# Two-block modulated token trunk: convolution with attention, then pooled gated mixing

A Trainium2 kernel in Tile, and a series of changes to it. Each change is traced through the code, then its result is given.

Most matrix products run on `T` from operands that `split` divides into a high part copied by `A` and a low part subtracted by `V` or `G`, three matmuls to each step. `Q` issues the printed transfers, and the small tags `raw`, `t`, `hi`, `lo`, `dh`, `dl` and `acc` pass two or three slots along. Under `tc.manual_schedule()` each engine takes its work in code order, and `Clock` decides that order: `later(k, fn)` places a piece of work k calls of `tick` further on. The second block computes eight `u` tiles, forms window means from them in `pool_chain`, mixes them in `pool_mix` and gates the result. Its output product is taken for row tile 0 directly and for four pairs of row tiles through seven block products each.

## The inputs

The reference program's inputs, by name, type and shape:

~~~text
x_prompt: float32 [1, 128, 1024]
x_sample: float32 [1, 1024, 1024]
cache_k: float32 [1, 1, 128, 2, 64]
cache_v: float32 [1, 1, 128, 2, 64]
c: float32 [1, 1024]
c_ctx: float32 [1024]
ada_w_e: float32 [1, 1024, 3072]
ada_b_e: float32 [1, 3072]
norm_g_e: float32 [1, 1024]
w_in_e: float32 [1, 1024, 3328]
conv_w: float32 [1, 3, 512]
conv_b: float32 [1, 512]
q_norm_g: float32 [1, 64]
k_norm_g: float32 [1, 64]
sink: float32 [1, 8]
w_out_e: float32 [1, 1024, 1024]
ada_w_o: float32 [1, 1024, 3072]
ada_b_o: float32 [1, 3072]
norm_g_o: float32 [1, 1024]
w_in_o: float32 [1, 1024, 2048]
pool_w: float32 [1, 4, 256, 256]
pool_scale: float32 [1, 1024]
w_out_o: float32 [1, 1024, 1024]
~~~

## The kernel

This version passes the check below. Parts that the changes do not touch are left out, as marked.

~~~python
from contextlib import ExitStack
import numpy as np
import concourse.bass as bass
import concourse.tile as tile
from concourse import mybir
from concourse._compat import with_exitstack
F32 = mybir.dt.float32
F32R = mybir.dt.float32r
AF = mybir.ActivationFunctionType
ALU = mybir.AluOpType
AX = mybir.AxisListType
PSUM = bass.MemoryType.PSUM
DRAM = bass.MemoryType.DRAM
P = 128
D = 1024
KT = D // P
NT = 9
CH = 384
NCH = 3
TOK = NT * P
NB = 8
EPS = 1e-6
NEG = -1e30
R_BE, R_GE, R_BO, R_GO, R_CW, R_CB, R_PS, R_END = 0, 24, 32, 56, 64, 76, 80, 88
U0, U1, UW = 8, 152, 1184
def f32(ap):
    return ap.bitcast(F32)
class Clock:
    def __init__(self):
        self.t, self.q, self.every = 0, {}, []
    def later(self, k, fn):
        self.q.setdefault(self.t + k, []).append(fn)
    def at(self, t, fn):
        self.q.setdefault(t, []).append(fn)
    def tick(self):
        self.t += 1
        for fn in self.q.pop(self.t, ()):
            fn()
        for fn in self.every:
            fn(self.t)
    def drain(self):
        while self.q:
            self.tick()
@with_exitstack
def trunk(ctx, tc, i, o):
    nc = tc.nc
    ctx.enter_context(tc.manual_schedule())
    S = ctx.enter_context(tc.tile_pool(name="S", bufs=1))
    ps = ctx.enter_context(tc.tile_pool(name="ps", bufs=1, space=PSUM))
    dram = ctx.enter_context(tc.tile_pool(name="dram", bufs=1, space=DRAM))
    V, A, T, G, Q = nc.vector, nc.scalar, nc.tensor, nc.gpsimd, nc.sync
    ck = Clock()
    later, tick = ck.later, ck.tick
    def acc(n=512):
        return ps.tile([P, n], F32, tag="acc", bufs=2, name="acc")
    def ptr(shape, dt=F32):
        return ps.tile(shape, dt, tag="tr", bufs=3, name="tr")
    def psc(n=512):
        return ps.tile([P, n], F32, tag="sc", bufs=2, name="sc")
    def po():
        return ps.tile([P, 512], F32, tag="o", bufs=1, name="po")
    def tt():
        return S.tile([P, 1024], F32, tag="t", bufs=2, name="t")
    def raw():
        return S.tile([P, 1024], F32, tag="raw", bufs=2, name="raw")
    def half_tile():
        return S.tile([P, 512], F32, tag="sg", bufs=2, name="sg")
    def wide():
        return S.tile([P, TOK], F32, tag="wide", bufs=1, name="wide")
    def split(hi, lo, src, eng=V):
        A.copy(hi, src)
        eng.tensor_tensor(out=lo, in0=src, in1=f32(hi), op=ALU.subtract)
    ident = S.tile([P, P], F32, name="ident")
    identr = S.tile([P, P], F32R, name="identr")
    ones2 = S.tile([P, 2], F32, name="ones2")
    onesr = S.tile([P, 2], F32R, name="onesr")
    mask = S.tile([P, 768], F32, name="mask")
    Lp = tc.tile_pool(name="L0", bufs=1, side="left")
    L = Lp.__enter__()
    rows = L.tile([P, P], F32, name="rows")
    crow = L.tile([16, P], F32, name="crow")
    colT = S.tile([P, R_END], F32, name="colT")
    bp1 = L.tile([P, 8], F32, name="bp1")
    gains = S.tile([P, 2, 64], F32, name="gains")
    sinkb = S.tile([P, 8], F32, name="sinkb")
    nsink = S.tile([P, 8], F32, name="nsink")
    epsc = S.tile([P, 1], F32, name="epsc")
    sc2 = S.tile([P, 2, KT], F32, name="sc2")
    c4 = L.tile([P, KT, 4], F32R, name="c4")
    ss = S.tile([P, 16], F32, name="ss")
    rstd = S.tile([P, 16], F32, name="rstd")
    sh_e = L.tile([P, KT, 2], F32, name="sh_e")
    s1_e = L.tile([P, KT, 2], F32, name="s1_e")
    sh_o = S.tile([P, KT, 2], F32, name="sh_o")
    s1_o = S.tile([P, KT, 2], F32, name="s1_o")
    V.memset(epsc, EPS)
    V.memset(ones2, 1.0)
    V.tensor_copy(onesr, ones2)
    def load_rows(dst, r0, src):
        Q.dma_start(out=dst[r0:r0 + src.shape[0], :], in_=src)
    def vec(name):
        return i[name].rearrange("a (k p) -> (a k) p", p=P)
# ... lines 103 to 106 left out
    def x_rows(src_p, src_s, t):
        return src_p if t == 0 else src_s[(t - 1) * P:t * P, :]
    def rsqrt(r, sq, scale, n, eng=G):
        m = S.tile([P, 10], F32, tag="nm_", bufs=2, name="nm_")[:, :n]
        eng.tensor_scalar(out=m, in0=sq, scalar1=scale, scalar2=EPS, op0=ALU.mult, op1=ALU.add)
        A.activation(r, sq, AF.Sqrt, scale=scale, bias=epsc)
        V.reciprocal(out=r, in_=r)
        eng.tensor_tensor(out=m, in0=m, in1=r, op=ALU.mult)
        eng.tensor_tensor(out=m, in0=m, in1=r, op=ALU.mult)
        eng.tensor_scalar(out=m, in0=m, scalar1=-0.5, scalar2=1.5, op0=ALU.mult, op1=ALU.add)
        eng.tensor_tensor(out=r, in0=r, in1=m, op=ALU.mult)
    def preload(fn):
        A.activation(ss[:, 15:16], epsc, fn)
    class Stream:
        def __init__(self, srcs, eng=G):
            self.eng = eng
            self.srcs, self.n_f, self.n_s, self.raws, self.w = srcs, 0, 0, {}, {}
            self.limit = len(srcs)
        def fetch(self, upto):
            while self.n_f < min(upto, self.limit):
                r = raw()
                src = self.srcs[self.n_f]
                v = r.rearrange("p (a b) -> p a b", a=src.shape[1])
                Q.dma_start(out=v, in_=src)
                self.raws[self.n_f] = v
                self.n_f += 1
        def split(self, upto, pieces=1, home=None, eng=None):
            while self.n_s < min(upto, self.limit):
                self.fetch(self.n_s + 1)
                r = self.raws.pop(self.n_s)
                pool, th, tl, bufs = home or (S, "hi", "lo", 2)
                wh = pool.tile(list(r.shape), F32R, tag=th, bufs=bufs, name="wh")
                wl = pool.tile(list(r.shape), F32R, tag=tl, bufs=bufs, name="wl")
                n = KT // pieces
                for k in range(0, KT, n):
                    split(wh[:, k:k + n], wl[:, k:k + n], r[:, k:k + n], eng or self.eng)
                self.w[self.n_s] = (wh, wl)
                self.n_s += 1
                self.fetch(self.n_s + 2)
        def start(self, k):
            self.split(k + 1)
            return self.w.pop(k)
    def wsrc(w, c0, n=P):
        return w[:, c0:c0 + n].rearrange("(k p) c -> p k c", p=P)
    def mm3(p, kt, lh, ll, rh, rl, first, last):
        T.matmul(p, lh, rh, start=first, stop=False)
        T.matmul(p, lh, rl, start=False, stop=False)
        T.matmul(p, ll, rh, start=False, stop=last)
    def zchunk(w, c, hh, hl, done):
        wh, wl = w
        p = acc(CH)
        sl = slice(c * CH, (c + 1) * CH)
        for kt in range(KT):
            mm3(p, kt, wh[:, kt, :], wl[:, kt, :], hh[:, kt, sl], hl[:, kt, sl], kt == 0, kt == KT - 1)
            if kt == KT - 1:
                later(2, lambda: done(c, p))
            if kt % 2 == 1:
                tick()
    def ztile(st, job, hh, hl, done, chunks=range(NCH)):
        w = st.start(job)
        later(3, lambda: st.split(job + 2))
        for c in chunks:
            zchunk(w, c, hh, hl, done)
    win = i["w_in_e"][0]
    C_BG, C_CG, C_XS, C_GA, C_Q, C_GB = 0, 512, 1024, 1536, 2048, 2816
# ... lines 172 to 175 left out
    X0 = S.tile([P, 4, 1024], F32, tag="y", bufs=2, name="X0")
    X1 = S.tile([P, 4, 1024], F32, tag="y", bufs=2, name="X1")
    X8 = tt()
    xt = [X0[:, k] for k in range(4)] + [X1[:, k] for k in range(4)] + [X8]
    hh = S.tile([P, KT, TOK], F32R, tag="hh", bufs=1, name="hh")
    hl = S.tile([P, KT, TOK], F32R, tag="hl", bufs=1, name="hl")
    wae = i["ada_w_e"][0]
    araw = {}
    def ada_load(kt):
        araw[kt] = L.tile([P, 2 * D], F32, tag="ar", bufs=3, name="ar")
        Q.dma_start(out=araw[kt], in_=wae[kt * P:(kt + 1) * P, 0:2 * D])
    def x_load(c):
        for t in range(3 * c, 3 * c + 3):
            Q.dma_start(out=xt[t], in_=x_rows(xp_dram, xs_dram, t))
    small = [(R_BE, vec("ada_b_e")), (R_GE, vec("norm_g_e")), (R_BO, vec("ada_b_o")), (R_GO, vec("norm_g_o")),
             (R_CW, i["conv_w"].rearrange("a w (k p) -> (a w k) p", p=P)), (R_CB, vec("conv_b")), (R_PS, vec("pool_scale"))]
    def small_load():
        if small:
            load_rows(rows, *small.pop(0))
# ... lines 195 to 207 left out
    def small_cols():
        pr = po()
        T.transpose(pr[:, :R_END], rows[:R_END, :], ident[:R_END, :R_END])
        V.tensor_copy(colT, pr[:, :R_END])
        V.tensor_scalar(out=bp1, in0=colT[:, R_BE + 8:R_BE + 16], scalar1=1.0, scalar2=None, op0=ALU.add)
    junk = tt()
    def square(t):
        A.activation(junk, xt[t], AF.Square, accum_out=ss[:, t:t + 1])
    def inv_rms(c, eng=G):
        t0 = 3 * c
        rsqrt(rstd[:, t0:t0 + 3], ss[:, t0:t0 + 3], 1.0 / D, 3, eng)
    def normed(t, act=False):
        if act:
            A.activation(xt[t], xt[t], AF.Copy, scale=rstd[:, t:t + 1])
        else:
            V.tensor_scalar(out=xt[t], in0=xt[t], scalar1=rstd[:, t:t + 1], scalar2=0.0, op0=ALU.mult, op1=ALU.add)
    ah, al = {}, {}
    def ada_split(kt):
        r = araw.pop(kt)
        for k in range(2):
            h_, l_ = (L.tile([P, D], F32R, tag=tag, bufs=3, name=tag) for tag in ("ah", "al"))
# ... lines 229 to 240 left out
    def ada_cols():
        r = L.tile([4, 2 * D], F32, tag="ar", bufs=3, name="row")
# ... lines 243 to 251 left out
        m = L.tile([P, 2 * KT, 2], F32, name="m")
# ... lines 253 to 258 left out
    def x_T(c, kt):
        p = ptr([P, 3, P])
        for k in range(3):
            T.transpose(p[:, k, :], xt[3 * c + k][:, kt * P:(kt + 1) * P], ident)
        xps[c, kt] = p.rearrange("p a b -> p (a b)")
    xT0 = L.tile([P, KT, CH], F32, name="xT0")
# ... lines 265 to 271 left out
    def modulate(c, kt):
        p = xT0[:, kt, :] if c == 0 else xps.pop((c, kt))
        ht = hts[c, kt] = L.tile([P, CH], F32, tag="ht", bufs=3, name="ht")
# ... lines 275 to 280 left out
    def h_split(c, kt):
        cs = slice(c * CH, (c + 1) * CH)
        split(hh[:, kt, cs], hl[:, kt, cs], hts.pop((c, kt)), G if c else V)
# ... lines 284 to 313 left out
    def first_done(c):
        for n, fn in enumerate((conv_cg, conv_xs)):
            fn(0, c, a0[c][n])
# ... lines 317 to 346 left out
    def cs_(c):
        return slice(c * CH, (c + 1) * CH)
    def conv_cg(j, c, z):
        if c == 0:
            cv["p"] = wide()
        A.copy(cv["p"][:, cs_(c)], z)
# ... lines 353 to 373 left out
    def conv_bg(j, c, z):
        V.tensor_tensor(out=yc[:, j, cs_(c)], in0=z, in1=yc[:, j, cs_(c)], op=ALU.mult)
# ... lines 376 to 389 left out
    class AdaSums:
        def __init__(self, groups, get, bufs, get_s, rows, get_b, apart):
            self.get, self.bufs, self.get_s, self.rows, self.loads, self.steps, self.aw = get, bufs, get_s, rows, [], [], {}
            self.get_b, self.b = get_b, {}
            for n, (src, third, half, bias, dst) in enumerate(groups):
                c0 = third * D + half * 512
                for kt in range(KT):
                    if kt % rows == 0:
                        self.loads.append((n, kt, src[kt * P:(kt + rows) * P, c0:c0 + 512].rearrange("(r p) c -> p r c", p=P)))
                    self.steps.append(lambda n=n, kt=kt: self.accum(n, kt))
                bias = None if bias is None else bias[0:1, third * D + half * 512:third * D + half * 512 + 512]
                fin = lambda cond, n=n, half=half, dst=dst: self.fin(n, cond, half, dst)
                if apart:
                    self.steps += [lambda n=n, bias=bias, fin=fin: (self.bias(n, bias), self.prep(n, 0), later(7, lambda: fin(0))),
                                   lambda n=n, fin=fin: (self.prep(n, 1), later(7, lambda: fin(1)))]
                else:
                    self.steps += [lambda n=n, bias=bias: (self.bias(n, bias), self.prep(n, 0)), lambda: None, lambda: None,
                                   lambda n=n, fin=fin: (fin(0), self.prep(n, 1)), lambda: None, lambda: None, lambda fin=fin: fin(1)]
            self.n_l = 0
        def fetch(self, upto):
            while self.n_l < min(upto, len(self.loads)):
                n, kt, src = self.loads[self.n_l]
                w = self.get().rearrange("p (r c) -> p r c", c=512)
                Q.dma_start(out=w, in_=src)
                for r in range(self.rows):
                    self.aw[n, kt + r] = w[:, r]
                self.n_l += 1
# ... lines 417 to 428 left out
        def bias(self, n, src):
            self.s = {}
            if src is not None:
                self.b[n] = self.get_b()
                Q.dma_start(out=self.b[n][:1, :], in_=src)
        def prep(self, n, cond):
            self.s[n, cond] = self.get_s()
            split(self.s[n, cond][:, 0, :], self.s[n, cond][:, 1, :], self.p[cond])
        def fin(self, n, cond, half, dst):
            p = ptr([P, 512])
            s = self.s.pop((n, cond))
            for k in range(2):
                T.matmul(p[:2, :], onesr, s[:, k, :], start=(k == 0), stop=(k == 1))
            r = half_tile()
            if n not in self.b:
                A.copy(r[:1, :], p[:1, :])
            else:
                V.tensor_tensor(out=r[:1, :], in0=p[:1, :], in1=self.b[n][:1, :], op=ALU.add)
            Q.dma_start(out=dst[cond:cond + 1, half * 512:(half + 1) * 512], in_=r[:1, :])
        def hold(self):
            self.bufs = 0
        def move(self, get, bufs):
            self.get = get
            self.hold()
# ... lines 453 to 455 left out
        def pump(self):
            if self.steps:
                self.steps.pop(0)()
    sums = {k: dram.tile([2, D], F32, name="sum_" + k) for k in ("gate_e", "sh", "sc", "gate_o")}
    Lp = tc.tile_pool(name="L1", bufs=1, side="left")
    L = Lp.__enter__()
    Ap = tc.tile_pool(name="A1", bufs=1, side="right")
    ada_pool = Ap.__enter__()
    Rp = tc.tile_pool(name="R1", bufs=1, side="right")
    R = Rp.__enter__()
    def aw_in(pool, tag, bufs):
        return lambda: pool.tile([P, 512], F32, tag=tag, bufs=bufs, name="aw")
    L1 = tc.tile_pool(name="L1w", bufs=1, side="left")
    ada = AdaSums([(wae, 2, h, i["ada_b_e"], sums["gate_e"]) for h in range(2)]
                  + [(i["ada_w_o"][0], th, h, None, sums[k]) for th, k in ((0, "sh"), (1, "sc")) for h in range(2)],
                  None, 5, lambda: ada_pool.tile([P, 2, 512], F32R, tag="as", bufs=2, name="as"), 1, None, True)
    wq_h = R.tile([P, KT, 512], F32R, name="wq_h")
    wq_l = R.tile([P, KT, 512], F32R, name="wq_l")
    wkv_h = L.tile([P, KT, 256], F32R, name="wkv_h")
    wkv_l = L.tile([P, KT, 256], F32R, name="wkv_l")
    Lw = L1.__enter__()
    ada.get, ada.get_b = aw_in(Lw, "aw", 5), lambda: Lw.tile([P, 512], F32, tag="b", bufs=1, name="b")
    yc = S.tile([P, 4, TOK], F32, tag="y", bufs=2, name="yc")
    qo = S.tile([P, NT, 4, P], F32, tag="y", bufs=2, name="qo")
    def load_cols(src, dst_h, dst_l, k0, nk, wait, eng=G):
        r = tt()
        v = r.rearrange("p (a b) -> p a b", a=nk)
        Q.dma_start(out=v, in_=src[k0 * P:(k0 + nk) * P, :].rearrange("(k p) c -> p k c", p=P))
        later(wait, lambda: split(dst_h[:, k0:k0 + nk, :], dst_l[:, k0:k0 + nk, :], v, eng))
    def out_gate(ft, c, z, batched):
        y = qo[:, 3 * c:3 * c + 3, ft, :]
        def fin(y, sg):
            A.activation(sg, sg if batched else z, AF.Silu)
            V.tensor_tensor(out=y, in0=y, in1=sg.rearrange("p (a b) -> p a b", b=P), op=ALU.mult)
# ... lines 490 to 506 left out
    def pump_ada(t):
        if t % pace[0] in pace[1]:
            ada.pump()
# ... lines 510 to 522 left out
    L1 = tc.tile_pool(name="L1k", bufs=1, side="left")
    Lk = L1.__enter__()
    kn = Lk.tile([P, NT, P], F32, name="kn")
    vn = Lk.tile([P, NT, P], F32, name="vn")
    box = {}
    def load_rope():
        box["rope"] = S.tile([P, 2, NB, 64], F32, tag="wide", bufs=1, name="rope")
        Q.dma_start(out=box["rope"], in_=i["k_rope"])
    later(4, load_rope)
    def heads(ap):
        return ap.rearrange("p (h d) -> p h d", d=64)
    def qkv_tile(t):
        pq, pk = acc(), ptr([P, 256])
        sl = slice(t * P, (t + 1) * P)
        s10 = S.tile([P, 10], F32, tag="s10", bufs=2, name="s10")
        r10 = S.tile([P, 10], F32, tag="r10", bufs=2, name="r10")
        qn = Lk.tile([P, 640], F32, tag="qn", bufs=1, name="qn")
        q3 = heads(qn)
        qdst = qo[:, t].rearrange("p a b -> p (a b)")
        def e0():
            box["sq"] = tt()
            A.activation(box["sq"][:, 0:512], pq, AF.Square)
            V.tensor_tensor(out=q3[:, 0:8], in0=heads(pq), in1=gains[:, 0:1, :].to_broadcast([P, 8, 64]), op=ALU.mult)
# ... lines 546 to 596 left out
    kds = []
    def kd_tile(get, srcs):
        kd = get().rearrange("p (b g e d) -> p b g e d", g=2, e=2, d=64)
        for b, src in srcs:
# ... lines 601 to 604 left out
    KD_AT = {0: lambda: kd_tile(half_tile, ((0, kn[:, 0:1, :]), (1, i["cache_k"][0].rearrange("b t h d -> t b (h d)")))),
             4: lambda: kd_tile(raw, ((0, kn[:, 1:5, :]),)), 7: lambda: kd_tile(raw, ((0, kn[:, 5:8, :]),))}
    def first_beside():
        st_e.limit = 8
        st_e.split(8)
# ... lines 610 to 617 left out
    cols_o = S.tile([P, 2, 2, KT], F32, name="cols_o")
    def odd_cols():
        for n, key in enumerate(("sh", "sc")):
            for cond in range(2):
                Q.dma_start(out=cols_o[:, n, cond, :], in_=sums[key][cond].rearrange("(k p) -> p k", p=P))
# ... lines 623 to 632 left out
    Rp = tc.tile_pool(name="R2", bufs=1, side="right")
    R = Rp.__enter__()
    kT = [R.tile([P, 2, 12 * P], F32R, name=f"kT{s}") for s in range(2)]
    vt = R.tile([P, 2, 10, 2, 64], F32R, name="vt")
# ... lines 637 to 639 left out
    C_POS, P_POS = (2, 5, 8), 11
    def col_of(b):
        return b + b // 2
    def cols(s, c0):
        return kT[s][:, :, c0 * P:(c0 + 1) * P]
    def v_split(v0, nb, src):
        dst = vt[:, :, v0:v0 + nb]
        split(dst[:, :, :, 0, :], dst[:, :, :, 1, :], src.rearrange("p b (g d) -> p g b d", g=2))
    def kv_ends():
# ... lines 649 to 660 left out
        later(1, place)
    def kv_half(half, g):
        p = ptr([P, 4, P])
        for b in range(4):
            T.transpose(p[:, b, :], kds[1 + half][:, b, g].rearrange("p a b -> p (a b)"), ident)
        def place():
            dst = [k[:, g, 6 * half * P:6 * (half + 1) * P].rearrange("p (a b) -> p a b", a=2)[:, :, 0:2 * P] for k in kT]
            split(*dst, p.rearrange("p (a c) b -> p a (c b)", a=2))
            if g == 1:
                v_split(4 * half, 4, vn[:, 1 + 4 * half:5 + 4 * half, :])
# ... lines 671 to 686 left out
    def nkeys(u):
        return segs(u[0])[1]
    def blocks(u):
        return segs(u[0])[2]
    ab = {}
    def att_bufs():
        ab["qT"] = S.tile([P, 2, 512], F32R, tag="t", bufs=2, name="qTb")
        ab["qd"] = S.tile([P, 2, 4, 2, 64], F32R, tag="t", bufs=2, name="qdb")
    def att_qd(u):
        t, g = u
        qd = ab["qd"][:, units.index(u) % 2]
        src = heads(qo[:, t, 2 * g:2 * g + 2, :].rearrange("p a b -> p (a b)"))
        split(qd[:, :, 0, :], qd[:, :, 1, :], src, G)
    def att_qT(u):
        p = ptr([P, 4, P], F32R)
        for h in range(4):
            T.transpose(p[:, h, :], ab["qd"][:, units.index(u) % 2, h].rearrange("p a b -> p (a b)"), identr)
        at[u, "pq"] = p
    def att_qc(u):
# ... lines 706 to 708 left out
        for k in ("mx", "nm", "es", "dn"):
            at[u, k] = S.tile([P, 4], F32, tag=k, bufs=4, name=k)
# ... lines 711 to 718 left out
    def att_max(u, hs):
# ... lines 720 to 722 left out
        for h in hs:
            s = L.tile([P, 512], F32, tag="s", bufs=10, name="s")
# ... lines 725 to 729 left out
    def att_exp(u, hs):
        nk = nkeys(u) * P
        for h in hs:
            s = at[u, "s", h][:, :nk]
            A.activation(s, s, AF.Exp, scale=0.125, bias=at[u, "nm"][:, h:h + 1], accum_out=at[u, "dn"][:, h:h + 1])
    def att_es(u):
        g = u[1]
        V.tensor_tensor(out=at[u, "es"], in0=at[u, "nm"], in1=sinkb[:, 4 * g:4 * g + 4], op=ALU.add)
    def att_ee(u):
        A.activation(at[u, "es"], at[u, "es"], AF.Exp)
    def att_den(u):
        V.tensor_tensor(out=at[u, "dn"], in0=at[u, "dn"], in1=at[u, "es"], op=ALU.add)
        V.reciprocal(out=at[u, "dn"], in_=at[u, "dn"])
    def att_p(u):
        nk = nkeys(u) * P
        for h in range(4):
            s = at[u, "s", h][:, :nk]
            G.tensor_scalar(out=s, in0=s, scalar1=at[u, "dn"][:, h:h + 1], scalar2=0.0, op0=ALU.mult, op1=ALU.add)
    def att_pT(u, kk):
        p = ptr([P, 4, P])
        for h in range(4):
            T.transpose(p[:, h, :], at[u, "s", h][:, kk * P:(kk + 1) * P], ident)
        at[u, "pp", kk] = p
    def att_pc(u, kk):
        pT = L.tile([P, 2, 512], F32R, tag="pT", bufs=3, name="pT")
        split(pT[:, 0, :], pT[:, 1, :], at.pop((u, "pp", kk)).rearrange("p a b -> p (a b)"))
        at[u, "pT", kk] = pT
# ... lines 757 to 764 left out
    def att_out(u):
        t, g = u
        tmp = L.tile([P, 2, P], F32, tag="om", bufs=1, name="om")
# ... lines 768 to 772 left out
        V.tensor_tensor(out=dst[64:128], in0=p4[64:128, :, 1, :], in1=tmp[64:128], op=ALU.add)
    def plan_unit(u, t0):
        at_ = lambda k, f, *a: ck.at(t0 + k, lambda: f(u, *a))
        at_(0, att_qd)
# ... lines 777 to 794 left out
    def swap_L():
# ... lines 796 to 798 left out
        Lp = tc.tile_pool(name="L2", bufs=1, side="left")
        L = Lp.__enter__()
# ... lines 801 to 803 left out
    def no_limit():
        st_e.limit = len(even_jobs)
        st_e.fetch(9)
# ... lines 807 to 814 left out
    def swap_pools(name):
        nonlocal Lp, Rp, L, R
        Lp.__exit__(None, None, None)
        Rp.__exit__(None, None, None)
        Lp = tc.tile_pool(name="L" + name, bufs=1, side="left")
        L = Lp.__enter__()
        Rp = tc.tile_pool(name="R" + name, bufs=1, side="right")
        R = Rp.__enter__()
    wo = {}
    def plan_wo(src, t0, gap, wait, name):
        def open_():
            swap_pools(name)
            for half, pool in enumerate((L, R)):
                wo[half] = (pool.tile([P, KT, 512], F32R, name=f"woh{half}"), pool.tile([P, KT, 512], F32R, name=f"wol{half}"))
        ck.at(t0, open_)
        for n in range(8):
            half, k = divmod(n, 4)
            ck.at(t0 + gap * n, lambda half=half, k=k: load_cols(src[:, half * 512:(half + 1) * 512], *wo[half], 2 * k, 2, wait, V))
    def ysplit(parts):
        yh = S.tile([P, KT, P], F32R, tag="hi", bufs=2, name="yh")
        yl = S.tile([P, KT, P], F32R, tag="lo", bufs=2, name="yl")
        for k, src in enumerate(parts):
            split(yh[:, 4 * k:4 * k + 4, :], yl[:, 4 * k:4 * k + 4, :], src)
        return yh, yl
    def load_gate(cond, key, dst):
        Q.dma_start(out=dst, in_=sums[key][cond:cond + 1, :].to_broadcast([P, D]))
    def out_phase(src_x, parts, gates, after, tail, n_t=NT, get_x=raw):
        def load_x(t):
            x = get_x()
            Q.dma_start(out=x, in_=src_x(t))
            return x
        nxt = [load_x(0), ysplit(parts(0))]
        for t in range(n_t):
            x, (yh, yl) = nxt
            gate = gates[0 if t == 0 else 1]
            def prefetch(t=t):
                nxt[:] = [load_x(t + 1), ysplit(parts(t + 1))]
# ... lines 852 to 870 left out
    gate_p, gate_s = tt(), S.tile([P, D], F32, tag="wide", bufs=1, name="gate_s")
    load_gate(0, "gate_e", gate_p)
    load_gate(1, "gate_e", gate_s)
    y1d = dram.tile([TOK, D], F32, name="y1d")
    hh2 = S.tile([P, KT, TOK], F32R, tag="hh", bufs=1, name="hh2")
    hl2 = S.tile([P, KT, TOK], F32R, tag="hl", bufs=1, name="hl2")
    def even_after(t, hs, x):
# ... lines 878 to 889 left out
        def trans(q):
            p = ptr([P, 4, P])
            for k in range(4):
                T.transpose(p[:, k, :], st["xn"][:, (4 * q + k) * P:(4 * q + k + 1) * P], ident)
            st[q] = p
        def mod(q):
            if q == 0:
                st["h"] = tt()
            for k in range(4):
                kt = 4 * q + k
                A.activation(st["h"][:, kt * P:(kt + 1) * P], st[q][:, k, :], AF.Identity,
                             scale=s1_o[:, kt, cond:cond + 1], bias=sh_o[:, kt, cond:cond + 1])
        def fin():
            hv = st["h"].rearrange("p (k t) -> p k t", t=P)
            V.tensor_copy(hh2[:, :, sl], hv)
            V.tensor_tensor(out=hl2[:, :, sl], in0=hv, in1=f32(hh2[:, :, sl]), op=ALU.subtract)
        later(1, norm)
        k = 4 if t == NT - 1 else 3
        later(k, lambda: trans(0))
        later(k + 1, lambda: (mod(0), trans(1)))
        later(k + 2, lambda: mod(1))
        later(k + 3, fin)
    wio = i["w_in_o"][0]
    order = list(range(KT - 1, -1, -1))
    st_o = Stream([wsrc(wio, k * P) for k in order] + [wsrc(wio, D + k * P) for k in order], V)
    st_o.limit = 1
    later(5, lambda: preload(AF.Sqrt))
    def st_o_first():
        st_o.fetch(1)
        later(3, lambda: st_o.split(1, 2))
    out_phase(lambda t: x_rows(xp_dram, xs_dram, t), lambda t: (yc[:, :, t * P:(t + 1) * P], qo[:, t]), (gate_p, gate_s), even_after, st_o_first)
    swap_pools("4")
    ptab = L.tile([P, 4, 2, 2, 8], F32, name="ptab")
    Q.dma_start(out=ptab, in_=i["k_ptab"])
    ada = AdaSums([(i["ada_w_o"][0], 2, h, i["ada_b_o"], sums["gate_o"]) for h in range(2)], tt, 1,
                  lambda: S.tile([P, 2, 512], F32R, tag="wide", bufs=1, name="as"), 2, half_tile, False)
    zT = [S.tile([P, 4, TOK], F32, tag="y", bufs=2, name=f"zT{k}") for k in range(2)]
    ub = [L.tile([P, UW], F32, name=f"u{k}") for k in range(3)]
    for u in ub:
        for lo, hi in ((0, U0), (U0 + P, U1), (U1 + D, UW)):
            V.memset(u[:, lo:hi], 0.0)
    dts, pws = {}, {}
    def pool_w_load(gi):
        r = tt()[:, :512].rearrange("p (a b) -> p a b", a=2)
        Q.dma_start(out=r, in_=i["pool_w"][0, gi].rearrange("(k p) c -> p k c", p=P))
        def fin():
            wh = L.tile([P, 2, 256], F32R, tag="pmh", bufs=2, name="pmh")
            wl = L.tile([P, 2, 256], F32R, tag="pml", bufs=2, name="pml")
            split(wh, wl, r)
            pws[gi] = (wh, wl)
        later(6, fin)
    def pool_chain(k):
        gi, u = k // 2, ub[k % 3]
        w = 2 << gi
        hw = w // 2
        pw = {}
        a, b = U0 - hw, U1 + D - hw
        def add(step):
            n = UW - (2 << step) + 1
            if step == 0:
                pw["s"] = L.tile([P, UW], F32, tag="pw", bufs=2, name="pw")
                V.tensor_tensor(out=pw["s"][:, 0:n], in0=u[:, 0:n], in1=u[:, 1:n + 1], op=ALU.add)
            else:
                s, d = pw["s"], 1 << step
                V.tensor_tensor(out=s[:, 0:n], in0=s[:, 0:n], in1=s[:, d:n + d], op=ALU.add)
        def mean():
            s = pw["s"]
            for si, (x0, n) in enumerate(((U0 - hw, P), (U1 - hw, D))):
                for e, c0 in ((0, x0), (1, x0 + n - hw)):
                    V.tensor_tensor(out=s[:, c0:c0 + hw], in0=s[:, c0:c0 + hw], in1=ptab[:, gi, si, e, :hw], op=ALU.mult)
            V.scalar_tensor_tensor(out=s[:, a:b], in0=s[:, a:b], scalar=1.0 / w, in1=u[:, U0:U1 + D], op0=ALU.mult, op1=ALU.subtract)
        def fin():
            s = pw["s"]
            dh = R.tile([P, TOK], F32R, tag="dh", bufs=3, name="dh")
            dl = R.tile([P, TOK], F32R, tag="dl", bufs=3, name="dl")
            for dst, src, n in ((0, U0 - hw, P), (P, U1 - hw, D)):
                split(dh[:, dst:dst + n], dl[:, dst:dst + n], s[:, src:src + n])
            dts[k] = (dh, dl)
        for step in range(gi + 1):
            later(1 + 2 * step, lambda step=step: add(step))
        later(2 * gi + 4, mean)
        later(2 * gi + (10 if gi > 1 else 7), fin)
    done_u = {}
    def u_done(k, c, z):
        u = ub[k % 3]
        if c == 0:
            A.copy(u[:, U0:U0 + P], z[:, :P])
            A.copy(u[:, U1:U1 + 256], z[:, P:])
        else:
            b = U1 + 256 + (c - 1) * CH
            A.copy(u[:, b:b + CH], z)
        done_u[k] = done_u.get(k, 0) + 1
        if done_u[k] == NCH:
            pool_chain(k)
    def pool_mix(gi):
        wh, wl = pws.pop(gi)
        dd = [dts.pop(2 * gi + e) for e in range(2)]
        for ct in range(2):
            ft = 2 * gi + ct
            cs = slice(ct * P, (ct + 1) * P)
            for c in range(NCH):
                sl = slice(c * CH, (c + 1) * CH)
                p = acc(CH)
                for k2 in range(2):
                    dh, dl = dd[k2]
                    mm3(p, k2, wh[:, k2, cs], wl[:, k2, cs], dh[:, sl], dl[:, sl], k2 == 0, k2 == 1)
                later(2, lambda p=p, ft=ft, sl=sl: A.activation(zT[ft // 4][:, ft % 4, sl], p, AF.Copy, scale=colT[:, R_PS + ft:R_PS + ft + 1]))
                tick()
    def g_done(k, c, z):
        sg = half_tile()[:, :CH]
        A.activation(sg, z, AF.Silu)
        y = zT[k // 4][:, k % 4, c * CH:(c + 1) * CH]
        V.tensor_tensor(out=y, in0=y, in1=sg, op=ALU.mult)
    def pump_odd(t):
        if t % 2 == 0:
            ada.pump()
    td = dram.tile([4, 4, P, 512], F32, name="td")
    wow = i["w_out_o"][0]
    def plan_blocks(t0):
        def open_():
            swap_pools("5")
            for half, pool in enumerate((L, R)):
                wo[half] = (pool.tile([P, KT, 512], F32R, name=f"woh{half}"), pool.tile([P, KT, 512], F32R, name=f"wol{half}"))
        ck.at(t0, open_)
        def unit(j):
            r, sums_ = [], {}
            def load():
                for kt in (j, j + 4):
                    r.append(tt())
                    Q.dma_start(out=r[-1], in_=wow[kt * P:(kt + 1) * P, :])
            def weights(e, half):
                split(wo[half][0][:, j + 4 * e, :], wo[half][1][:, j + 4 * e, :], r[e][:, half * 512:(half + 1) * 512])
            def piece(ti):
                b11, b12, b21, b22 = (r[e][:, h * 512:(h + 1) * 512] for e in range(2) for h in range(2))
                if ti in (0, 2):
                    d = sums_[ti] = L.tile([P, 512], F32, tag="st", bufs=2, name="st")
                else:
                    d = {1: b11, 3: b21}[ti]
                a_, b_ = {0: (b12, b11), 1: (b22, sums_.get(0)), 2: (b22, b12), 3: (b21, b11)}[ti]
                V.tensor_tensor(out=d, in0=a_, in1=b_, op=ALU.subtract)
                Q.dma_start(out=td[ti, j], in_=d)
            load()
            for n, (e, half) in enumerate(((0, 0), (0, 1), (1, 0), (1, 1))):
                later(4 + n, lambda e=e, half=half: weights(e, half))
            for n, ti in enumerate((2, 0, 1, 3)):
                later(8 + 2 * n, lambda ti=ti: piece(ti))
        for j in range(4):
            ck.at(t0 + 1 + 18 * j, lambda j=j: unit(j))
    def odd_out():
        gate_p, gate_s = tt(), S.tile([P, D], F32, tag="wide", bufs=1, name="gate_s")
        load_gate(0, "gate_o", gate_p)
        load_gate(1, "gate_o", gate_s)
        dst = lambda t: x_rows(o["y_prompt"][0], o["y_sample"][0], t)
        blocks = {"11": [w[:, 0:4] for w in wo[0]], "21": [w[:, 4:8] for w in wo[0]], "22": [w[:, 4:8] for w in wo[1]]}
        xs = {}
        def open_blocks():
            ta, tb = (S.tile([P, 8192], F32R, tag=tag, bufs=1, name="tb") for tag in ("hh", "hl"))
            stage = []
            def load(ti, k):
                stage.append(raw())
                Q.dma_start(out=stage[-1].rearrange("p (k c) -> p k c", k=2), in_=td[ti, 2 * k:2 * k + 2].rearrange("k p c -> p k c"))
            def done(t_, k):
                split(t_[:, 0, 2 * k:2 * k + 2], t_[:, 1, 2 * k:2 * k + 2], stage.pop(0).rearrange("p (k c) -> p k c", k=2))
            pieces, at_tick = [], (3, 5, 7, 10, 12, 14, 16, 18)
            for ti in (1, 2, 0, 3):
                t_ = (ta, tb)[ti // 2][:, 4096 * (ti % 2):4096 * (ti % 2 + 1)].rearrange("p (h k c) -> p h k c", h=2, k=4)
                blocks["t%d" % (ti + 1)] = [t_[:, h] for h in range(2)]
                pieces += [(ti, k, t_) for k in range(2)]
            for n, (ti, k, t_) in enumerate(pieces):
                if n < 2:
                    load(ti, k)
                else:
                    later(at_tick[n - 2] + 1, lambda ti=ti, k=k: load(ti, k))
                later(at_tick[n], lambda t_=t_, k=k: done(t_, k))
            for e in range(2):
                later(at_tick[6 + e] + 1, lambda e=e: load_xs(0, e))
        def load_xs(pr, e):
            xs[pr, e] = (raw(), ck.t)
            t = 1 + 2 * pr + e
            Q.dma_start(out=xs[pr, e][0], in_=y1d[t * P:(t + 1) * P, :])
        def y_(t, kh):
            return zT[kh][:, :, t * P:(t + 1) * P]
        n_a = [0]
        def slot():
            n_a[0] += 1
            return S.tile([P, 2, 4, P], F32R, tag=("hi", "lo")[n_a[0] % 2], bufs=2, name="ab")
        flat = lambda ap: ap.rearrange("p a b -> p (a b)")
        sf = {}
        def prep(pr, name):
            t1, t2 = 1 + 2 * pr, 2 + 2 * pr
            s = slot()
            part = mask[:, 0:512].rearrange("p (a b) -> p a b", b=P)
            sub = lambda out, a, b: V.tensor_tensor(out=out, in0=a, in1=b, op=ALU.subtract)
            if name == "p1":
                sf[pr] = [L.tile([P, 4, P], F32, tag="st", bufs=2, name="sf") for k in range(2)]
                G.tensor_tensor(out=sf[pr][0], in0=y_(t2, 0), in1=y_(t2, 1), op=ALU.add)
                G.tensor_tensor(out=sf[pr][1], in0=sf[pr][0], in1=y_(t1, 0), op=ALU.subtract)
                src = y_(t1, 0)
            elif name == "p2":
                src = y_(t1, 1)
            elif name == "p3":
                src = part
                sub(src, y_(t1, 1), sf[pr][1])
            elif name == "p4":
                src = y_(t2, 1)
            elif name == "p5":
                src = sf[pr][0]
            elif name == "p6":
                src = sf[pr][1]
            elif name == "p7":
                src = part
                sub(src, y_(t1, 0), y_(t2, 0))
            split(s[:, 0], s[:, 1], src)
            ready[pr, name] = s
        right = {"p1": "11", "p2": "21", "p3": "22", "p4": "t4", "p5": "t1", "p6": "t2", "p7": "t3"}
        orders = [["p1", "p2", "p3", "p6", "p7", "p5", "p4"]] + [["p1", "p2", "p6", "p7", "p5", "p3", "p4"]] * 3
        seq = [(pr, name) for pr in range(4) for name in orders[pr]]
        ready, tmp, seen, n_out = {}, {}, set(), {}
        def out(pr, e, half, c, tm, store=True):
            hs = slice(half * 512, (half + 1) * 512)
            V.tensor_tensor(out=tm, in0=c, in1=gate_s[:, hs], op=ALU.mult)
            def add():
                if (pr, e) not in xs or ck.t < xs[pr, e][1] + 3:
                    return later(1, add)
                x = xs[pr, e][0]
                V.tensor_tensor(out=x[:, hs], in0=x[:, hs], in1=tm, op=ALU.add)
                if store:
                    n_out[pr, e] = n_out.get((pr, e), 0) + 1
                    if n_out[pr, e] == 2 and pr < 3:
                        later(1, lambda: load_xs(pr + 1, e))
                    Q.dma_start(out=dst(1 + 2 * pr + e)[:, hs], in_=x[:, hs])
            add()
        def after(pr, name, p):
            add = lambda out, a, b: V.tensor_tensor(out=out, in0=a, in1=b, op=ALU.add)
            u2, u3 = (tmp[pr, "u"][:, k * 512:(k + 1) * 512] for k in range(2)) if (pr, "u") in tmp else (None, None)
            seen.add((pr, name))
            if name == "p1":
                tmp[pr, "p1"] = half_tile()
                A.copy(tmp[pr, "p1"], p)
            elif name == "p2":
                add(p, p, tmp[pr, "p1"])
                out(pr, 0, 0, p, half_tile())
            elif name == "p6":
                u = tmp[pr, "u"] = tt()
                add(u[:, 0:512], p, tmp[pr, "p1"])
            elif name == "p7":
                add(u3, p, u2)
                if pr == 3:
                    c = half_tile()
                    out(pr, 1, 0, u3, c, store=False)
            elif name == "p5":
                add(u2, p, u2)
                add(p, p, u3)
                out(pr, 1, 1, p, half_tile())
            elif name == "p4":
                if pr == 3:
                    out(pr, 1, 0, p, u3)
                else:
                    add(p, p, u3)
                    out(pr, 1, 0, p, u3)
            if name == "p3":
                tmp[pr, "p3"] = p
            if name in ("p3", "p5") and {(pr, "p3"), (pr, "p5")} <= seen:
                p = tmp[pr, "p3"]
                add(p, p, u2)
                out(pr, 0, 1, p, u2)
        def first_pair():
            for n in range(2):
                prep(*seq[n])
        later(1, open_blocks)
        def nothing():
            pass
        out_phase(lambda t: y1d[t * P:(t + 1) * P, :], lambda t: (zT[0][:, :, t * P:(t + 1) * P], zT[1][:, :, t * P:(t + 1) * P]), (gate_p, gate_s),
                  lambda t, hs, x: Q.dma_start(out=dst(t)[:, hs], in_=x[:, hs]), first_pair, 1, tt)
        for n, (pr, name) in enumerate(seq):
            if n + 2 < len(seq):
                later(1, lambda n=n: prep(*seq[n + 2]))
            p = (acc, psc, lambda: ptr([P, 512]))[n % 3]()
            a = ready.pop((pr, name))
            bh, bl = blocks[right[name]]
            for kt in range(4):
# ... lines 1171 to 1173 left out
                if kt % 2 == 1:
                    tick()
    def u_chunk(n, w, c):
        zchunk(w, c, hh2, hl2, lambda c_, z: u_done(order[n], c_, z))
    later(1, lambda: pool_w_load(3))
    w_a = st_o.start(0)
    def more(n, upto):
        st_o.limit = n
        st_o.fetch(upto)
# ... lines 1183 to 1187 left out
    w_b = st_o.start(1)
    u_chunk(1, w_b, 0)
    u_chunk(1, w_b, 1)
    u_chunk(0, w_a, 2)
    later(3, lambda: st_o.split(3))
    u_chunk(1, w_b, 2)
    preload(AF.Silu)
    for n in range(2, KT):
        w = st_o.start(n)
        later(3, lambda n=n: st_o.split(n + 2))
        if n % 2 == 0:
            pool_w_load(order[n] // 2)
        if n == 4:
            later(8, lambda: ck.every.append(pump_odd))
        for c in range(NCH):
            if n % 2 == 0 and n > 2 and c == 0:
                pool_mix(order[n] // 2 + 2)
            u_chunk(n, w, c)
    for n in range(KT):
        if n == 0:
            pool_mix(1)
        if n == 1:
            ck.every.remove(pump_odd)
            while ada.steps:
                ada.pump()
            pool_mix(0)
            plan_blocks(ck.t + 8)
        ztile(st_o, KT + n, hh2, hl2, lambda c, z, n=n: g_done(order[n], c, z))
    odd_out()
    ck.drain()
    Lp.__exit__(None, None, None)
    Rp.__exit__(None, None, None)
_INS = ["x_prompt", "x_sample", "cache_k", "cache_v", "c", "c_ctx", "ada_w_e", "ada_b_e", "norm_g_e", "w_in_e",
        "conv_w", "conv_b", "q_norm_g", "k_norm_g", "sink", "w_out_e", "ada_w_o", "ada_b_o", "norm_g_o", "w_in_o",
        "pool_w", "pool_scale", "w_out_o"]
_OUTS = [("y_prompt", (1, 128, 1024)), ("y_sample", (1, 1024, 1024)), ("new_cache_k", (1, 1, 128, 2, 64)), ("new_cache_v", (1, 1, 128, 2, 64))]
def _tables():
    f = np.float32
    q = np.arange(P)[:, None]
    j = np.arange(P)[None, :]
    mask = np.zeros((P, 768), f)
    mask[:, 128:256] = np.where(j >= q, 0, NEG)
# ... lines 1230 to 1247 left out
def kernel(**inputs):
# ... lines 1249 to 1256 left out
    for name, a in arrays.items():
        ins[name[3:]] = nc.dram_tensor(name, a.shape, mybir.dt.from_np(a.dtype), kind="ExternalInput").ap()
    for name, shape in _OUTS:
        outs[name] = nc.dram_tensor("out_" + name, shape, F32, kind="ExternalOutput").ap()
# ... lines 1261 to 1265 left out
~~~

## The check

Each version is built for the chip and then run in the instruction-level simulator with its race detector on. The run must end, and the outputs must be finite and agree with the reference within bounds. A version can fail by a data race (a PSUM bank conflict among them), a semaphore race, a deadlock, NaN or inf, wrong values, a read of memory that it has not written, or a refusal by the build. The simulator fills memory that was never written with NaN and refuses most reads of bytes that still belong to an earlier tile. Tile gives a tile its slot at its first write; tiles of one tag take their slots in the order in which the code first writes them, while other ready work may be reordered; a deadlock over slots is found when the kernel is built.

## Change 1, to the kernel above

~~~diff
--- before.py
+++ after.py
@@ -968,7 +968,7 @@
         for step in range(gi + 1):
             later(1 + 2 * step, lambda step=step: add(step))
         later(2 * gi + 4, mean)
-        later(2 * gi + (10 if gi > 1 else 7), fin)
+        later(2 * gi + 7, fin)
     done_u = {}
     def u_done(k, c, z):
         u = ub[k % 3]
@@ -1050,7 +1050,7 @@
                 Q.dma_start(out=stage[-1].rearrange("p (k c) -> p k c", k=2), in_=td[ti, 2 * k:2 * k + 2].rearrange("k p c -> p k c"))
             def done(t_, k):
                 split(t_[:, 0, 2 * k:2 * k + 2], t_[:, 1, 2 * k:2 * k + 2], stage.pop(0).rearrange("p (k c) -> p k c", k=2))
-            pieces, at_tick = [], (3, 5, 7, 10, 12, 14, 16, 18)
+            pieces, at_tick = [], (3, 5, 7, 11, 13, 15, 17, 19)
             for ti in (1, 2, 0, 3):
                 t_ = (ta, tb)[ti // 2][:, 4096 * (ti % 2):4096 * (ti % 2 + 1)].rearrange("p (h k c) -> p h k c", h=2, k=4)
                 blocks["t%d" % (ti + 1)] = [t_[:, h] for h in range(2)]
~~~

The change runs `fin` of `pool_chain` three ticks earlier for `gi` 2 and 3, and runs the last five `done` splits of `open_blocks`, with the loads tied to them, one tick later. Two things are to be checked: whether each `dh` and `dl` slot has had its `pool_mix` reads issued before `fin` rewrites it, and whether every `ta` and `tb` piece is split before the matmuls that read it.

Count ticks from the start of `u_chunk(0, w_a, 2)`. A `zchunk` takes four and calls `done` one tick after its end, so chains 7 to 0 begin at 5, 9, 21, 33, 51, 63, 81 and 93. `fin` runs at 18, 22, 32, 44, 60, 72, 88 and 100, and `pool_mix` for `gi` 3 to 0 covers 32–38, 62–68, 92–98 and 110–116. With three slots, the takers at 44, 60, 72, 88 and 100 replace tiles whose last reads are issued by 38, 38, 68, 68 and 98. Every mix also finds both its tiles written.

Now count from the tick of `open_blocks`. The splits of `t2`, `t3`, `t1` and `t4` end at 5, 11, 15 and 19. Row tile 0 needs 2 × 8 × 3 = 48 matmuls, eight ticks at the six per tick of the printed loops. The products therefore begin at 7, and `p6`, `p7`, `p5` and `p4` at 13, 15, 17 and 19. `tick()` issues the split due at 19 before the code reaches the matmuls of `p4`.

Verdict: it passes the check.

Result: the version passed the check.

## Change 2, on top of change 1

~~~diff
--- before.py
+++ after.py
@@ -935,7 +935,7 @@
         def fin():
             wh = L.tile([P, 2, 256], F32R, tag="pmh", bufs=2, name="pmh")
             wl = L.tile([P, 2, 256], F32R, tag="pml", bufs=2, name="pml")
-            split(wh, wl, r)
+            split(wh, wl, r, G)
             pws[gi] = (wh, wl)
         later(6, fin)
     def pool_chain(k):
@@ -963,7 +963,7 @@
             dh = R.tile([P, TOK], F32R, tag="dh", bufs=3, name="dh")
             dl = R.tile([P, TOK], F32R, tag="dl", bufs=3, name="dl")
             for dst, src, n in ((0, U0 - hw, P), (P, U1 - hw, D)):
-                split(dh[:, dst:dst + n], dl[:, dst:dst + n], s[:, src:src + n])
+                split(dh[:, dst:dst + n], dl[:, dst:dst + n], s[:, src:src + n], G)
             dts[k] = (dh, dl)
         for step in range(gi + 1):
             later(1 + 2 * step, lambda step=step: add(step))
~~~

The change moves the low-part subtractions of `pool_w_load` and of `fin` in `pool_chain` from `V` to `G`. Two things are to be checked: whether each `pw` slot stays untouched by a later chain's `add` until `G` has read it, and whether `G`, `V`, `A` and `T` can pass the `dh`, `dl`, `pmh` and `pml` slots along without a circular wait.

`pw` has two slots, so chain k's first `add` takes the slot of chain k + 2. Counted from the start of `u_chunk(0, w_a, 2)`, at four ticks per chunk and six per `pool_mix`, chains 7 to 0 begin at 5, 9, 21, 33, 51, 63, 81 and 93. Their `fin` calls run at 18, 22, 32, 44, 60, 72, 88 and 100. The adds at 22, 34, 52, 64, 82 and 94 stand behind the `fin` calls at 18, 22, 32, 44, 60 and 72. A slot passes on only when all accessors of its tile are done, `G` among them.

`dh` and `dl` have three slots; the takers at 44, 60, 72, 88 and 100 follow mixes whose parts are issued by 38, 38, 68, 68 and 98. The third and fourth `pmh` and `pml` are written at 38 and 68, behind the last parts of `pool_mix(3)` and `pool_mix(2)`.

Each subtraction on `G` needs the `A.copy` just before it, `mean` on `V` three ticks earlier or a load on `Q`, and matmuls already queued on `T`. No queue waits for later code.

Verdict: it passes the check.

Result: the version passed the check.

## Change 3, on top of change 1

~~~diff
--- before.py
+++ after.py
@@ -1153,6 +1153,8 @@
                 p = tmp[pr, "p3"]
                 add(p, p, u2)
                 out(pr, 0, 1, p, u2)
+                if pr < 3:
+                    later(1, lambda: load_xs(pr + 1, 0))
         def first_pair():
             for n in range(2):
                 prep(*seq[n])
~~~

The change adds, after the output of the first row tile's second half in each pair but the last, a scheduled call of `load_xs(pr + 1, 0)`. Two things are to be checked: whether each `xs[pr + 1, 0]` is loaded only once, counting the load that `n_out` triggers, and whether each `raw` slot is reused only after its earlier tile's last addition and store are issued.

`n_out[pr, 0]` reaches 2 when both outputs of `(pr, 0)` are added, and `later(1, lambda: load_xs(pr + 1, e))` then loads the next tile. The new line adds another call for the same key, so it is loaded twice. This second fault lies behind the first on `Q`, because the new call is the earlier one.

Count from `open_blocks`. `load_xs(0, 0)` runs at 18, and `ck.t < xs[pr, e][1] + 3` puts off both additions on it, from `p2` and from `p3` with `p5`, until 21. Row tile 0's 48 matmuls, six per tick, make `p5`, the sixth product, run from 17 to 19. Its `after`, taken as called at that end because the call is left out, defers the `add`, and the new `load_xs(1, 0)` goes out at 20, just behind `load_xs(0, 1)`.

The two `raw` slots are held by `xs[0, 0]` and `xs[0, 1]`. The new load stops `Q` until one is freed. `xs[0, 0]` is freed by its two stores, queued on `Q` from 21, and `xs[0, 1]` by stores later still. All stand behind the load, which waits for them: a deadlock.

Verdict: it deadlocks.

Result: the version deadlocked.

~~~text
DeadlockException: Deadlock detected!
Tile sf_8335 (needed by I-8337, InstTensorTensor from kernel.py::1085) is waiting for a slot of tag 'st' of pool 'L5' (bufs=2); all of that tag's slots are held by sf_8175, sf_8176.
Tile raw_8204 (needed by I-8205, InstDMACopy from kernel.py::1069) is waiting for a slot of tag 'raw' (without tag= or offset=, a tile's tag is its name) of pool 'S' (bufs=2); all of that tag's slots are held by raw_8172, raw_8202.
If the tiles on a line above must be live at the same time, raise bufs= for their tag or give some of them another tag.
  line 1263, in kernel: with tile.TileContext(nc) as tc:
~~~

## Change 4, on top of change 1

~~~diff
--- before.py
+++ after.py
@@ -1139,20 +1139,23 @@
                     out(pr, 1, 0, u3, c, store=False)
             elif name == "p5":
                 add(u2, p, u2)
-                add(p, p, u3)
-                out(pr, 1, 1, p, half_tile())
+                c = half_tile()
+                add(c, p, u3)
+                out(pr, 1, 1, c, c)
             elif name == "p4":
                 if pr == 3:
-                    out(pr, 1, 0, p, u3)
+                    out(pr, 1, 0, p, u3, V)
                 else:
-                    add(p, p, u3)
-                    out(pr, 1, 0, p, u3)
+                    add(u3, p, u3)
+                    out(pr, 1, 0, u3, u3)
+                    later(1, lambda: load_xs(pr + 1, 1))
             if name == "p3":
                 tmp[pr, "p3"] = p
             if name in ("p3", "p5") and {(pr, "p3"), (pr, "p5")} <= seen:
-                p = tmp[pr, "p3"]
-                add(p, p, u2)
-                out(pr, 0, 1, p, u2)
+                add(u2, tmp[pr, "p3"], u2)
+                out(pr, 0, 1, u2, u2)
+                if pr < 3:
+                    later(1, lambda: load_xs(pr + 1, 0))
         def first_pair():
             for n in range(2):
                 prep(*seq[n])
~~~

The change writes several sums of `after` into SBUF tiles instead of PSUM, passes `V` as a sixth argument to one `out` call, and adds two `load_xs` calls. Two things are to be checked: whether each `xs[pr + 1, e]` is loaded once, counting the load under `n_out`, and whether `V` in the position of `store` leaves the last `p4` output added and stored.

The `n_out` branch in `out` stays, and it loads `xs[pr + 1, e]` once two outputs of `(pr, e)` are added. The two new calls ask for the same keys, so each is loaded twice. The repeats come after the first new call, which already stops `Q`.

`out(pr, e, half, c, tm, store=True)` receives `V` as `store`. An engine object is true, so the last `p4` output is added and the `Q.dma_start` under `if store:` is issued; this place holds.

What decides is the `raw` tag with its two slots. Counted from `open_blocks`, `load_xs(0, 0)` runs at 18 and its additions are held until 21. Row tile 0's 48 matmuls, six per tick, put `p5` of pair 0 at 17 to 19. Its `after`, taken as called at that end because the call is left out, defers the addition and sends `load_xs(1, 0)` at 20, right behind `load_xs(0, 1)`. Both slots are then held, by `xs[0, 0]` and `xs[0, 1]`. The load blocks `Q`, the stores that free either tile are queued on `Q` behind it, and neither slot is ever returned.

Verdict: it deadlocks.

Result: the version deadlocked.

~~~text
DeadlockException: Deadlock detected!
Tile sf_8337 (needed by I-8339, InstTensorTensor from kernel.py::1085) is waiting for a slot of tag 'st' of pool 'L5' (bufs=2); all of that tag's slots are held by sf_8175, sf_8176.
Tile raw_8204 (needed by I-8205, InstDMACopy from kernel.py::1069) is waiting for a slot of tag 'raw' (without tag= or offset=, a tile's tag is its name) of pool 'S' (bufs=2); all of that tag's slots are held by raw_8172, raw_8202.
If the tiles on a line above must be live at the same time, raise bufs= for their tag or give some of them another tag.
  line 1264, in kernel: with tile.TileContext(nc) as tc:
~~~

## Change 5, on top of change 1

~~~diff
--- before.py
+++ after.py
@@ -829,7 +829,7 @@
         ck.at(t0, open_)
         for n in range(8):
             half, k = divmod(n, 4)
-            ck.at(t0 + gap * n, lambda half=half, k=k: load_cols(src[:, half * 512:(half + 1) * 512], *wo[half], 2 * k, 2, wait, V))
+            ck.at(t0 + gap * n, lambda half=half, k=k: load_cols(src[:, half * 512:(half + 1) * 512], *wo[half], 2 * k, 2, wait))
     def ysplit(parts):
         yh = S.tile([P, KT, P], F32R, tag="hi", bufs=2, name="yh")
         yl = S.tile([P, KT, P], F32R, tag="lo", bufs=2, name="yl")
@@ -911,7 +911,7 @@
         later(k + 3, fin)
     wio = i["w_in_o"][0]
     order = list(range(KT - 1, -1, -1))
-    st_o = Stream([wsrc(wio, k * P) for k in order] + [wsrc(wio, D + k * P) for k in order], V)
+    st_o = Stream([wsrc(wio, k * P) for k in order] + [wsrc(wio, D + k * P) for k in order])
     st_o.limit = 1
     later(5, lambda: preload(AF.Sqrt))
     def st_o_first():
@@ -1064,9 +1064,9 @@
             for e in range(2):
                 later(at_tick[6 + e] + 1, lambda e=e: load_xs(0, e))
         def load_xs(pr, e):
-            xs[pr, e] = (raw(), ck.t)
+            xs[pr, e] = raw()
             t = 1 + 2 * pr + e
-            Q.dma_start(out=xs[pr, e][0], in_=y1d[t * P:(t + 1) * P, :])
+            Q.dma_start(out=xs[pr, e], in_=y1d[t * P:(t + 1) * P, :])
         def y_(t, kh):
             return zT[kh][:, :, t * P:(t + 1) * P]
         n_a = [0]
@@ -1104,19 +1104,16 @@
         right = {"p1": "11", "p2": "21", "p3": "22", "p4": "t4", "p5": "t1", "p6": "t2", "p7": "t3"}
         orders = [["p1", "p2", "p3", "p6", "p7", "p5", "p4"]] + [["p1", "p2", "p6", "p7", "p5", "p3", "p4"]] * 3
         seq = [(pr, name) for pr in range(4) for name in orders[pr]]
-        ready, tmp, seen, n_out = {}, {}, set(), {}
+        ready, tmp, seen = {}, {}, set()
         def out(pr, e, half, c, tm, store=True):
             hs = slice(half * 512, (half + 1) * 512)
             V.tensor_tensor(out=tm, in0=c, in1=gate_s[:, hs], op=ALU.mult)
             def add():
-                if (pr, e) not in xs or ck.t < xs[pr, e][1] + 3:
+                if (pr, e) not in xs:
                     return later(1, add)
-                x = xs[pr, e][0]
+                x = xs[pr, e]
                 V.tensor_tensor(out=x[:, hs], in0=x[:, hs], in1=tm, op=ALU.add)
                 if store:
-                    n_out[pr, e] = n_out.get((pr, e), 0) + 1
-                    if n_out[pr, e] == 2 and pr < 3:
-                        later(1, lambda: load_xs(pr + 1, e))
                     Q.dma_start(out=dst(1 + 2 * pr + e)[:, hs], in_=x[:, hs])
             add()
         def after(pr, name, p):
@@ -1147,12 +1144,15 @@
                 else:
                     add(p, p, u3)
                     out(pr, 1, 0, p, u3)
+                    later(1, lambda: load_xs(pr + 1, 1))
             if name == "p3":
                 tmp[pr, "p3"] = p
             if name in ("p3", "p5") and {(pr, "p3"), (pr, "p5")} <= seen:
                 p = tmp[pr, "p3"]
                 add(p, p, u2)
                 out(pr, 0, 1, p, u2)
+                if pr < 3:
+                    later(1, lambda: load_xs(pr + 1, 0))
         def first_pair():
             for n in range(2):
                 prep(*seq[n])
~~~

The change moves the `plan_wo` and `st_o` subtractions to `G`, removes the tick test and `n_out` from `out`, and calls `load_xs` for the next pair from `after`. Two things are to be checked: whether each such `load_xs` follows every deferred `add` and store of the `raw` tile it replaces, and whether the `t`, `raw`, `hi` and `lo` slots allow `G` to proceed without a circular wait.

`load_xs(0, 0)` and `load_xs(0, 1)` are queued when `open_blocks` runs, for 18 and 20 ticks later, so within those ticks they precede any deferred `add`. The addition of `p2` is issued at 18. Row tile 0's 48 matmuls, six per tick, put `p5` at 17 to 19 and `p4` at 19 to 21. When `after` takes `p5`, `xs[0, 0]` exists and its second store is issued at once; the load of `xs[1, 0]` comes a tick later. The `p5` addition on `xs[0, 1]` is issued at 20, that of `p4` immediately, and `load_xs(1, 1)` follows both. In later pairs the key exists, so `out` finishes before `later(1, ...)` is called.

On `G`, each subtraction needs only a load earlier on `Q`, the `A.copy` in front of it and a target. The `wo` tiles carry no shared tag. A `t` tile needs nothing more than its own split. Job n + 1 takes its `hi` and `lo` slots behind job n − 1's matmuls, from n = 2 on three ticks into job n, and `self.fetch(self.n_s + 2)` follows the split that frees `raw`. No wait points forward.

Verdict: it passes the check.

Result: the version passed the check.

## Change 6, to the kernel above

~~~diff
--- before.py
+++ after.py
@@ -937,7 +937,7 @@
             wl = L.tile([P, 2, 256], F32R, tag="pml", bufs=2, name="pml")
             split(wh, wl, r)
             pws[gi] = (wh, wl)
-        later(6, fin)
+        later(15, fin)
     def pool_chain(k):
         gi, u = k // 2, ub[k % 3]
         w = 2 << gi
@@ -968,7 +968,7 @@
         for step in range(gi + 1):
             later(1 + 2 * step, lambda step=step: add(step))
         later(2 * gi + 4, mean)
-        later(2 * gi + (10 if gi > 1 else 7), fin)
+        later(14 if gi < 3 else 16, fin)
     done_u = {}
     def u_done(k, c, z):
         u = ub[k % 3]
@@ -984,17 +984,21 @@
     def pool_mix(gi):
         wh, wl = pws.pop(gi)
         dd = [dts.pop(2 * gi + e) for e in range(2)]
-        for ct in range(2):
+        def part(ct, c):
             ft = 2 * gi + ct
-            cs = slice(ct * P, (ct + 1) * P)
-            for c in range(NCH):
-                sl = slice(c * CH, (c + 1) * CH)
-                p = acc(CH)
-                for k2 in range(2):
-                    dh, dl = dd[k2]
-                    mm3(p, k2, wh[:, k2, cs], wl[:, k2, cs], dh[:, sl], dl[:, sl], k2 == 0, k2 == 1)
-                later(2, lambda p=p, ft=ft, sl=sl: A.activation(zT[ft // 4][:, ft % 4, sl], p, AF.Copy, scale=colT[:, R_PS + ft:R_PS + ft + 1]))
-                tick()
+            cs, sl = slice(ct * P, (ct + 1) * P), slice(c * CH, (c + 1) * CH)
+            p = acc(CH)
+            for k2 in range(2):
+                dh, dl = dd[k2]
+                mm3(p, k2, wh[:, k2, cs], wl[:, k2, cs], dh[:, sl], dl[:, sl], k2 == 0, k2 == 1)
+            later(2, lambda: A.activation(zT[ft // 4][:, ft % 4, sl], p, AF.Copy, scale=colT[:, R_PS + ft:R_PS + ft + 1]))
+            tick()
+        return [lambda ct=ct, c=c: part(ct, c) for ct in range(2) for c in range(NCH)]
+    def mixed(parts, chunk):
+        for c in range(NCH):
+            for _ in range(2 if parts else 0):
+                parts.pop(0)()
+            chunk(c)
     def g_done(k, c, z):
         sg = half_tile()[:, :CH]
         A.activation(sg, z, AF.Silu)
@@ -1034,7 +1038,7 @@
             for n, ti in enumerate((2, 0, 1, 3)):
                 later(8 + 2 * n, lambda ti=ti: piece(ti))
         for j in range(4):
-            ck.at(t0 + 1 + 18 * j, lambda j=j: unit(j))
+            ck.at(t0 + 1 + 16 * j, lambda j=j: unit(j))
     def odd_out():
         gate_p, gate_s = tt(), S.tile([P, D], F32, tag="wide", bufs=1, name="gate_s")
         load_gate(0, "gate_o", gate_p)
@@ -1199,20 +1203,16 @@
             pool_w_load(order[n] // 2)
         if n == 4:
             later(8, lambda: ck.every.append(pump_odd))
-        for c in range(NCH):
-            if n % 2 == 0 and n > 2 and c == 0:
-                pool_mix(order[n] // 2 + 2)
-            u_chunk(n, w, c)
+        mixed(pool_mix(order[n] // 2 + 2) if n % 2 == 0 and n > 2 else [], lambda c: u_chunk(n, w, c))
     for n in range(KT):
-        if n == 0:
-            pool_mix(1)
         if n == 1:
             ck.every.remove(pump_odd)
             while ada.steps:
                 ada.pump()
-            pool_mix(0)
-            plan_blocks(ck.t + 8)
-        ztile(st_o, KT + n, hh2, hl2, lambda c, z, n=n: g_done(order[n], c, z))
+            plan_blocks(ck.t + 20)
+        w = st_o.start(KT + n)
+        later(3, lambda n=n: st_o.split(KT + n + 2))
+        mixed(pool_mix(1 - n) if n < 2 else [], lambda c: zchunk(w, c, hh2, hl2, lambda c_, z, n=n: g_done(order[n], c_, z)))
     odd_out()
     ck.drain()
     Lp.__exit__(None, None, None)
~~~

The change interleaves the parts of `pool_mix` with the z chunks, delays the `fin` of `pool_w_load` and that of `pool_chain` for `gi` 0 and 1, and retimes `plan_blocks`. Two things are to be checked: whether each `dh` and `dl` slot has its last `pool_mix` read issued before a later `fin` writes it, and whether `r` keeps its `t` slot for fifteen ticks without blocking other users of that tag.

Count from the start of `u_chunk(0, w_a, 2)`. A chunk takes four ticks, and a job with two parts before each chunk takes 18. Chains 7 to 0 begin at 5, 9, 21, 33, 51, 63, 81 and 93; with delays of 16 for `gi` 3 and 14 otherwise, `fin` runs at 21, 25, 35, 47, 65, 77, 95 and 107. The last parts of `pool_mix(3)`, `(2)` and `(1)` are issued at 45, 75 and 105. The takers of a reused `dh` or `dl` slot, at 47, 65, 77, 95 and 107, replace tiles last read at 45, 45, 75, 75 and 105. Both inputs of each mix, which begin at 32, 62, 92 and 110, are written before it.

`r` holds a `t` slot from 8 to 23, from 32 to 47 and from 62 to 77. The other printed taker in those ticks is `ada`, built with `tt` and 1, so two slots serve both. The delayed `fin` writes the third and fourth `pmh` at 47 and 77, behind the parts at 45 and 75. `plan_blocks` takes `t` from 131, when `ada.steps` is empty; its pools change at 130, after the last part at 123, and each unit issues its last piece 14 ticks in, before the next unit at 16.

Verdict: it passes the check.

Result: the version passed the check.

## Change 7, on top of change 6

~~~diff
--- before.py
+++ after.py
@@ -968,7 +968,7 @@
         for step in range(gi + 1):
             later(1 + 2 * step, lambda step=step: add(step))
         later(2 * gi + 4, mean)
-        later(14 if gi < 3 else 16, fin)
+        later(2 * gi + (10 if gi > 1 else 7), fin)
     done_u = {}
     def u_done(k, c, z):
         u = ub[k % 3]
~~~

The change returns the delay of `fin` in `pool_chain` to `2 * gi + (10 if gi > 1 else 7)`, which is earlier for `gi` 0 and 1. Two things are to be checked: whether `mean` has been issued on `s` before each `fin` splits it, and whether the interleaved `pool_mix` parts that read a `dh` or `dl` slot are issued before `fin` writes its next tile.

`mean` runs at `2 * gi + 4` and `fin` at `2 * gi + 7` or `2 * gi + 10`, so each `s` has its mean issued on `V` before it is split. That place holds.

Count from the start of job `n` 6. `mixed` issues parts of `pool_mix(2)` at 0, 1, 6, 7, 12 and 13, with chunks at 2–6, 8–12 and 14–18. Chain 2 begins at 1, and its `fin` at 10. The three `dh` slots then hold chains 5, 4 and 3. Chains 5 and 4 are still to be read by the parts at 12 and 13, and chain 3 waits for `pool_mix(1)`.

`A.copy` into the new `dh` therefore stops `A`, which under `tc.manual_schedule()` takes its work in code order. `acc` has two slots. The part at 12 takes one already evacuated at 9. The part at 13 needs that of the chunk ended at 12, whose `u_done` copy is issued at 13 on `A`, behind the stopped copy. `T` waits for `A` to free `acc`, and `A` waits for that very part to release `dh`.

Verdict: it deadlocks.

Result: the version deadlocked.

~~~text
DeadlockException: Deadlock detected!
Tile t_6849 (needed by I-6850, InstDMACopy from kernel.py::413) is waiting for a slot of tag 't' (without tag= or offset=, a tile's tag is its name) of pool 'S' (bufs=2); all of that tag's slots are held by t_6662, t_6742.
Tile dh_6841 (needed by I-6843, InstTensorCopy from kernel.py::71) is waiting for a slot of tag 'dh' (without tag= or offset=, a tile's tag is its name) of pool 'R4' (bufs=3); all of that tag's slots are held by dh_6468, dh_6592, dh_6715.
Tile acc_6873 (needed by I-6874, InstMatmult from kernel.py::152) is waiting for a slot of tag 'acc' (without tag= or offset=, a tile's tag is its name) of pool 'ps' (bufs=2); all of that tag's slots are held by acc_6827, acc_6865.
If the tiles on a line above must be live at the same time, raise bufs= for their tag or give some of them another tag.
[cut]
~~~

## Change 8, to the kernel above

~~~diff
--- before.py
+++ after.py
@@ -963,12 +963,12 @@
             dh = R.tile([P, TOK], F32R, tag="dh", bufs=3, name="dh")
             dl = R.tile([P, TOK], F32R, tag="dl", bufs=3, name="dl")
             for dst, src, n in ((0, U0 - hw, P), (P, U1 - hw, D)):
-                split(dh[:, dst:dst + n], dl[:, dst:dst + n], s[:, src:src + n])
+                split(dh[:, dst:dst + n], dl[:, dst:dst + n], s[:, src:src + n], G)
             dts[k] = (dh, dl)
         for step in range(gi + 1):
             later(1 + 2 * step, lambda step=step: add(step))
         later(2 * gi + 4, mean)
-        later(2 * gi + (10 if gi > 1 else 7), fin)
+        later(2 * gi + 7, fin)
     done_u = {}
     def u_done(k, c, z):
         u = ub[k % 3]
~~~

The change moves the low-part subtractions of `fin` in `pool_chain` from `V` to `G` and runs `fin` three ticks earlier for `gi` 2 and 3. Two things are to be checked: whether each `dh` and `dl` slot has its `pool_mix` reads issued before `fin` takes it, and whether each `pw` slot is kept from a later chain's `add` until `G` has read it.

`dh` and `dl` have three slots each, filled by `fin` in the order of chains 7 to 0. From the start of `u_chunk(0, w_a, 2)`, at four ticks per chunk and six per `pool_mix`, the chains begin at 5, 9, 21, 33, 51, 63, 81 and 93, and `fin` runs at 18, 22, 32, 44, 60, 72, 88 and 100. `pool_mix(3)`, `(2)` and `(1)` are issued in 32–38, 62–68 and 92–98. The five takers of a used slot, from 44 on, replace tiles read by 38, 38, 68, 68 and 98, so for these slots `A.copy` and `G` wait only for matmuls already queued on `T`.

A chain's first `add` comes one tick after its start and takes the `pw` slot of the chain two before. The adds at 22, 34, 52, 64, 82 and 94 follow the `fin` calls at 18, 22, 32, 44, 60 and 72. `V` must wait until `G` is done with `s`, and `G` needs, besides those matmuls, only the `A.copy` in front of it and a `mean` issued three ticks before. `V` never waits for work that depends on that later `add`.

Verdict: it passes the check.

Result: the version passed the check.
